# A change to a kernel

A Trainium2 kernel in raw Bass for eight cores. Each change is traced through the code before it is run; then its result is given, and at the end why.

## The inputs

From the reference program:

~~~python
D_MODEL = 2048
BATCH = 4
SEQ = 2048
DEPTH = 2
DEC_BATCH = 32
DEC_SEQ = 1
PAST_LEN = 16384
MIX_WIDTH = D_MODEL
ATTN_WIDTH = MIX_WIDTH // 2
GM_WIDTH = MIX_WIDTH - ATTN_WIDTH
HEAD_DIM = 64
N_HEADS = ATTN_WIDTH // HEAD_DIM
N_KV_HEADS = N_HEADS // 4
GQA_GROUP = N_HEADS // N_KV_HEADS
WINDOW = 128
ROPE_THETA = 10000.0
CHUNK = 128
GM_HEADS = 8
GM_HD = GM_WIDTH // GM_HEADS
D_FF = 11 * D_MODEL // 4
CONV_W = 3
KV_WIDTH = N_KV_HEADS * HEAD_DIM
IN_COLS = ATTN_WIDTH + 2 * KV_WIDTH + 2 * GM_WIDTH
EPS = 1e-6
NEG = -1e30
def setup_inputs(seed: int = 0) -> dict:
    key = jax.random.key(seed)
    ks = jax.random.split(key, 24)
    nrm = lambda k, shape, s: jax.random.normal(k, shape, dtype=jnp.float32) * s
    D = D_MODEL
    return {
        "x_prompt": nrm(ks[0], (BATCH, SEQ, D), 1.0),
        "x_sample": nrm(ks[1], (DEC_BATCH, DEC_SEQ, D), 1.0),
        "cache_k": nrm(ks[2], (DEPTH, DEC_BATCH, WINDOW, N_KV_HEADS, HEAD_DIM), 1.0),
        "cache_v": nrm(ks[3], (DEPTH, DEC_BATCH, WINDOW, N_KV_HEADS, HEAD_DIM), 1.0),
        "state_conv": nrm(ks[4], (DEPTH, DEC_BATCH, CONV_W - 1, D_FF), 1.0),
        "c_prompt": nrm(ks[5], (BATCH, D), 1.0),
        "c_sample": nrm(ks[6], (DEC_BATCH, D), 1.0),
        "w_ada": nrm(ks[7], (DEPTH, D, 6 * D), 0.3 * D ** -0.5),
        "b_ada": nrm(ks[8], (DEPTH, 6 * D), 0.02),
        "g_norm1": 1.0 + nrm(ks[9], (DEPTH, D), 0.02),
        "g_norm2": 1.0 + nrm(ks[10], (DEPTH, D), 0.02),
        "w_in": nrm(ks[11], (DEPTH, D, IN_COLS), D ** -0.5),
        "gm_gain": 1.0 + nrm(ks[12], (DEPTH, GM_WIDTH), 0.02),
        "gm_ws": nrm(ks[13], (DEPTH, GM_HEADS, CHUNK, CHUNK), CHUNK ** -0.5),
        "gm_bs": 1.0 + nrm(ks[14], (DEPTH, GM_HEADS, CHUNK), 0.02),
        "sinks": nrm(ks[15], (DEPTH, N_HEADS), 1.0),
        "w_out": nrm(ks[16], (DEPTH, MIX_WIDTH, D), MIX_WIDTH ** -0.5),
        "w_gate": nrm(ks[17], (DEPTH, D, D_FF), D ** -0.5),
        "w_up": nrm(ks[18], (DEPTH, D, D_FF), D ** -0.5),
        "conv_w": nrm(ks[19], (DEPTH, CONV_W, D_FF), CONV_W ** -0.5),
        "conv_b": nrm(ks[20], (DEPTH, D_FF), 0.02),
        "w_down": nrm(ks[21], (DEPTH, D_FF, D), D_FF ** -0.5),
        "g_final": 1.0 + nrm(ks[22], (D,), 0.02),
    }
~~~

## The kernel

This version passes the check below. Parts that the changes do not touch are left out, as marked.

~~~python
import contextlib
import numpy as np
import concourse.bass as bass
import concourse.mybir as mybir
from concourse.bass_utils import run_bass_kernel_spmd
F32 = mybir.dt.float32
BF16 = mybir.dt.bfloat16
AF = mybir.ActivationFunctionType
ALU = mybir.AluOpType
AX = mybir.AxisListType
D = 2048
NCH = 16
DFF = 5632
NFF = 44
SG = 4
C0 = 124
X0 = 252
PC = 1408
HW = PC - C0 + SG
XW = PC - X0 + SG
PAST = 16384
# ... lines 22 to 28 stand in the diff
    return list(zip(cut[:-1], cut[1:]))
TABLE = [("cT", 80), ("b", 192), ("g", 80), ("cw", 264), ("cb", 88), ("sk", 32), ("skr", 4), ("w00", 16), ("flag", 1),
# ... lines 31 to 45 left out
def slab_list():
    out = [("ada", 0, j) for j in FIRST]
# ... lines 48 to 62 stand in the diff
                out += [("dn", l, fc // 4 - 1, (fc % 4) // 2)]
            if l == 0:
# ... lines 65 to 69 left out
SLABS = slab_list()
SLAB = {k: s for s, k in enumerate(SLABS)}
class Counts:
    def __init__(self, nc, es, noted):
        self.nc, self.es, self.noted = nc, es, noted
# ... lines 75 to 80 left out
    def up(self, name, key=None, by=1):
        sem = self.sem(name)
        self.n[name] += by
        self.now[name, key] = self.n[name]
        return sem, by
    def at(self, name, key=None):
        sem = self.sem(name)
# ... lines 88 to 99 stand in the diff
    return home, before
def emit(nc, es, noted):
    def din(name, shape):
        return nc.dram_tensor(name, list(shape), F32, kind="ExternalInput").ap()
    def dout(name, shape):
        return nc.dram_tensor(name, list(shape), F32, kind="ExternalOutput").ap()
    w_all = din("w_all", [len(SLABS), 128, 4096])
    x0_d = din("x0", [128, NCH, X0 - C0])
    x_d = din("x", [128, NCH, XW])
# ... lines 109 to 114 left out
    wsT_d = din("wsT", [2, 128, 8 * 128])
    gain_d = din("gain", [2, 1024])
# ... lines 117 to 121 left out
    gmvs_o = dout("gmvs", [2, SG, 1024])
    akeep_o = dout("akeep", [2, 128, NFF * 6])
# ... lines 124 to 135 stand in the diff
    tableb = sb("tableb_s", [128, TABBW], BF16)
    scT = sb("scT", [128, NCH, 5], BF16)
# ... lines 138 to 141 left out
    eps = sb("eps", [128, 1])
    sacc = sb("sacc", [128, NCH, SG])
# ... lines 144 to 149 stand in the diff
    def tabb(name, a=0, b=None):
        o, w = TABB[name]
        return tableb[:, o + a:o + (w if b is None else b)]
    ident, ones, mean = tabb("ident"), tabb("ones"), tabb("mean")
    bank = [es.enter_context(nc.psum_tensor("P%d" % i, [128, 512], F32)) for i in range(8)]
# ... lines 155 to 157 left out
    busy = [("banks", None)] * 8
    at_bank = {}
    def nxt():
        b = turn[0]
        turn[0] = (b + 1) % around[0]
        return b
    home, before = slab_homes(noted)
    nth = [1 + home[:s].count(home[s]) for s in range(len(SLABS))]
    finished = [0]
    def done(s, name, key):
        T.now["order", s] = finished[0]
        T.now["done", s] = (name, key)
        finished[0] += 1
# ... lines 171 to 176 stand in the diff
    def slab(s, k):
        return ring[home[s]][:, :].rearrange("p (k n) -> p k n", k=k)
    hc = lambda g: g - C0
    xc = lambda g: g - X0
    def pe_ada(l, j):
        s = SLAB["ada", l, j]
        b = nxt()
        at_bank["ada", l, j] = b
        pe_slab(s)
        pe.wait_ge(*at(*busy[b]))
        v = slab(s, 16)
        for q in range(2):
            for c in range(NCH):
                ins = pe.matmul(bank[b][:, q * 8:q * 8 + 5], v[:, c, q * 128:(q + 1) * 128], scT[:, c, :], start=(c == 0),
                                stop=(c == NCH - 1))
        ins.then_inc(*up("ada_mm", (l, j)))
        done(s, "ada_mm", (l, j))
        busy[b] = ("ada_add", (l, j))
    def dve_ada(l, j):
        b = at_bank["ada", l, j]
        dve.wait_ge(*at("ada_mm", (l, j)))
        dve.tensor_tensor(out=modT[:, l, 2 * j:2 * j + 2, :],
                          in0=bank[b][:, 0:16].rearrange("p (q n) -> p q n", q=2)[:, :, 0:5],
                          in1=tab("b", l * 96 + 2 * j, l * 96 + 2 * j + 2).unsqueeze(2).to_broadcast([128, 2, 5]),
                          op=ALU.add).then_inc(*up("ada_add", (l, j)))
    def dve_gain(l, pi):
        off = 16 if pi == 0 else 64
# ... lines 204 to 229 left out
        for name, key in ready:
# ... lines 231 to 248 left out
        busy[q] = ("nrm_sqrt", (nm, n))
# ... lines 250 to 265 left out
        for name, key in h_free:
# ... lines 267 to 302 left out
        for name, key in h_free:
# ... lines 304 to 318 left out
    def prologue():
# ... lines 320 to 394 left out
        def pe_side():
            pe.wait_ge(*at("scT"))
            pe.wait_ge(*at("tableb_in"))
            around[0] = 4
            for k, j in enumerate(FIRST):
                pe_ada(0, j)
                if k < 4:
                    for n in range(nt):
                        pe_mean(nt * k + n)
            around[0] = 8
# ... lines 405 to 415 left out
        def dve_side():
            dve.memset(sacc[:, :, :], 0.0).then_inc(*up("banks"))
            dve.memset(eps[:, :], EPS).then_inc(*up("eps"))
            dve.wait_ge(*at("table_in"))
            dve.tensor_scalar(out=nsk[:, :], in0=tab("sk"), scalar1=-1.0, scalar2=None, op0=ALU.mult).then_inc(*up("nsk", 0))
            dve.tensor_scalar(out=nskr[:, :], in0=tab("skr"), scalar1=-1.0, scalar2=None, op0=ALU.mult).then_inc(
                *up("nsk", 1))
            for j in FIRST[:FREE]:
                dve_ada(0, j)
            for n in range(nt):
                norm_dve_root(nm, n)
            for k in range(8):
                for j in FIRST[max(2 * k, FREE):2 * k + 2]:
                    dve_ada(0, j)
                dve_pair(k)
        def pool_side():
            pool.dma_start(out=tableb[:, :], in_=tableb_d).then_inc(*up("tableb_in", None, 16))
# ... lines 433 to 438 stand in the diff
        kb0, qb0, o0 = L["kb"], L["qb"], L["o0"]
        qh = 128 * qb0 - 4
        NK = 11 - kb0
        kvs = list(range(kb0, 11)) + ["small"]
        qs = list(range(qb0, 11)) + ["small"]
        nq = len(qs)
        WX = PC + SG - o0
        offs = [0]
        def mem(name, shape, dt=F32):
            size = int(np.prod(shape[1:])) * (4 if dt == F32 else 2)
            t = place("%s_%d" % (name, l), offs[0], shape, dt)
            offs[0] += -(-size // 32) * 32
            return t
# ... lines 452 to 455 left out
        kb = [mem("kb%d" % i, [128, 128], BF16) for i in range(2)]
# ... lines 457 to 471 left out
        o_out = offs[0]
        PT = [mem("PT%d" % i, [128, 8, 128], BF16) for i in range(2)]
# ... lines 474 to 481 stand in the diff
            if b != "small":
                return b - 1
            return 10 + l + (1 if kind == "q" else 0)
        def rows(b):
            return 8 if b == "small" else 128
        def pe_kv(p, n):
# ... lines 488 to 494 left out
            pe.wait_ge(*at(*busy[q]))
# ... lines 496 to 536 left out
        def pe_qtr(p, n):
# ... lines 538 to 541 left out
            src = qb[n % 2]
# ... lines 543 to 612 left out
        def pe_values(p, n):
# ... lines 614 to 630 left out
            else:
                pe.wait_ge(*at("p_T", (l, p, n, 0)))
                pe.wait_ge(*at("p_Td", (l, p, n, 1)))
                for i in range(2):
                    for par in range(2):
                        for kc in range(2):
                            ins = pe.matmul(bank[q][64 * par:64 * par + 64, i * 256:(i + 1) * 256],
                                            V[:, qs[n] - 1 - kb0 + kc, i * 64:(i + 1) * 64],
                                            PT[i][:, par * 4 + kc * 2:par * 4 + kc * 2 + 2, :], start=(kc == 0),
# ... lines 640 to 645 stand in the diff
                pe_slab(SLAB["kv", l, p])
                for t in range(len(kvs) + 1):
# ... lines 648 to 653 left out
                for t in range(nq + 4):
                    if t < nq:
                        pe_q(p, t)
                    if 0 <= t - 2 < nq:
# ... lines 658 to 663 stand in the diff
                        pe_ada(0, ada[8 * p + t - 1][2])
                    if 0 <= t - 2 < nq:
                        pe_scores(p, t - 2)
            around[0] = 8
        def act_exp(p, n):
            if qs[n] == "small":
# ... lines 670 to 672 left out
                act.activation(out=Ps[:, :], in_=bank[q][0:64, 0:136], func=AF.Exp, bias=s[0:64, 1, 0:1], scale=0.125,
                               accum_out=s[0:64, 3, 0:1]).then_inc(*up("exp", (l, p, n, 1)))
# ... lines 675 to 715 left out
        def act_o(p, n):
# ... lines 717 to 719 left out
            src = bank[q][:, 0:512].rearrange("p (c n) -> p c n", c=4)
            if b == "small":
                src = bank[q][:, 0:32].rearrange("p (c n) -> p c n", c=4)
# ... lines 723 to 726 left out
            else:
                act.activation(out=actA[:, 4 * p:4 * p + 4, ac(128 * b):ac(128 * b) + 128], in_=src,
                               func=AF.Copy).then_inc(*up("o_T", (l, p, n)))
        def act_kv(p, n):
# ... lines 731 to 735 left out
            if b in (10, "small"):
                f = vf if b == 10 else vs_
                act.activation(out=f[0:R, :], in_=bank[q][0:R, 128:256], func=AF.Copy).then_inc(*up("v_f32", (l, p, n)))
            act.activation(out=dst, in_=bank[q][0:R, 128:256], func=AF.Copy).then_inc(*up("v_copy", (l, p, n)))
        def act_kT(p, n):
            b = kvs[n]
            R = rows(b)
            q = at_bank["ktr", p, n]
            act.wait_ge(*at("k_tr", (l, p, n)))
# ... lines 745 to 750 stand in the diff
            for p in range(2):
                if p:
                    act.wait_ge(*at("pv_mm", (l, p - 1, nq - 1)))
# ... lines 754 to 759 left out
                for t in range(nq + 4):
                    if 0 <= t - 3 < nq:
                        act_exp(p, t - 3)
                    if 0 <= t - 2 < nq:
# ... lines 764 to 769 stand in the diff
            x = src.rearrange("p (h a f) -> p h a f", h=nh, a=2)
            cb = tab("cos", ri * 32, ri * 32 + 32)[0:R, :].unsqueeze(1).to_broadcast([R, 2 * nh, 32])
# ... lines 772 to 778 left out
            dve.tensor_tensor(out=b[:, :, 1, :], in0=x[:, :, 0, :], in1=sn, op=ALU.mult).then_inc(*up("rope_t", key))
            dve.wait_ge(*at("rope_t", key))
            return dve.tensor_tensor(out=dst, in0=a, in1=tb[0:R, 0:64 * nh], op=ALU.add)
        def dve_small_h():
            dve.wait_ge(*at("h_act", (nm, len(TILES[nm]) - 1, 3)))
# ... lines 784 to 829 left out
        def dve_small_q(p):
            n = nq - 1
            q = at_bank["qtr", p, n]
            src = bankb[q][0:64, 0:64].rearrange("p (i r) -> p i r", i=2)
# ... lines 834 to 897 left out
        def dve_pT(p, n):
# ... lines 899 to 902 left out
            if n:
                dve.wait_ge(*at("pv_mm", (l, p, n - 1)))
            else:
# ... lines 906 to 911 stand in the diff
            dve.memset(Qz[:, :, :], 0.0).then_inc(*up("Qz_zero", l))
            for p in range(2):
# ... lines 914 to 917 left out
                for t in range(nq + 4):
# ... lines 919 to 926 left out
                    if 0 <= t - 3 < nq:
# ... lines 928 to 936 stand in the diff
                elif l:
                    pool.wait_ge(*at("down_mm", (0, 10, 15, 2)))
                    pool.wait_ge(*at("keep_out", 0))
                pool.dma_start(out=cK[:, :, :].rearrange("p k n -> p (k n)"), in_=ckT_d[l, p]).then_inc(
                    *up("cache_in", (l, p, 0), 16))
                pool.dma_start(out=cV[:, :, :].rearrange("p k n -> p (k n)"), in_=cv_d[l, p]).then_inc(
                    *up("cache_in", (l, p), 16))
# ... lines 944 to 949 stand in the diff
                sp.wait_ge(*at("k_f32", (l, p, n10)))
                sp.dma_start(out=kwin_o[l, :, cols], in_=kf[:, :]).then_inc(*up("kv_out", (l, p, 0), 16))
                sp.wait_ge(*at("v_f32", (l, p, n10)))
                sp.dma_start(out=vwin_o[l, :, cols], in_=vf[:, :]).then_inc(*up("kv_out", (l, p, 1), 16))
                sp.wait_ge(*at("k_f32", (l, p, nsm)))
                sp.dma_start(out=kws_o[l, :, 127, cols], in_=ks_[4:8, :]).then_inc(*up("kv_out", (l, p, 2), 16))
# ... lines 956 to 962 stand in the diff
        dve.wait_ge(*at(*wait))
        ins = dve.scalar_tensor_tensor(out=xT[:, m, xc(a):xc(a) + p], in0=bank[b][:, 0:p],
                                       scalar=modT[:, l, gate + m, 0:1], in1=xT[:, m, xc(a):xc(a) + p], op0=ALU.mult,
                                       op1=ALU.add)
        if z == PC + SG:
            ins = dve.tensor_copy(out=sacc[:, m, :], in_=bank[b][:, p:w])
        ins.then_inc(*up(*mark))
    def dve_samples(l, gate, wait, key):
        dve.wait_ge(*at(*wait))
        dve.tensor_tensor(out=sacc[:, :, :], in0=sacc[:, :, :], in1=modT[:, l, gate:gate + 16, 1:5], op=ALU.mult).then_inc(
            *up("x_s1", key))
        dve.wait_ge(*at("x_s1", key))
        dve.tensor_tensor(out=xT[:, :, xc(PC):xc(PC) + SG], in0=xT[:, :, xc(PC):xc(PC) + SG], in1=sacc[:, :, :],
                          op=ALU.add).then_inc(*up("x_s2", key))
    def pe_out(l, kind, act_of, order, tiles, extra):
        seen = []
        o0 = LAYER[l]["o0"]
        for n, (j, ti) in enumerate(order):
# ... lines 981 to 986 left out
            for mi in range(4):
# ... lines 988 to 990 left out
                pe.wait_ge(*at(*busy[b]))
# ... lines 992 to 994 left out
                ins.then_inc(*up("out_mm", (l, kind, m, ti)))
# ... lines 996 to 1064 stand in the diff
                pe_slab(s)
            v = slab(s, 16)
            for ti, (a, z) in enumerate(tiles):
                q = nxt()
                at_bank["u", h, ti] = q
                pe.wait_ge(*at(*busy[q]))
                for c in range(NCH):
                    ins = pe.matmul(bank[q][:, 0:z - a], v[:, c, (h % 2) * 128:(h % 2) * 128 + 128], hT[:, c, hc(a):hc(z)],
                                    start=(c == 0), stop=(c == NCH - 1))
# ... lines 1074 to 1081 stand in the diff
                at_bank["sg", h, x] = q
                pe.wait_ge(*at(*busy[q]))
# ... lines 1084 to 1180 stand in the diff
            for h in range(8):
# ... lines 1182 to 1204 stand in the diff
            for n in [NG - 1, NG - 2] + list(range(NG - 2)):
                b = groups[n]
# ... lines 1207 to 1211 left out
                else:
                    ins = dve.scalar_tensor_tensor(out=Gall[:, :, n, :], in0=Gall[:, :, n, :], scalar=rstd[:, n, 1:2],
                                                   in1=gain[:, :].rearrange("p (h c) -> p h c", h=8), op0=ALU.mult,
# ... lines 1215 to 1243 stand in the diff
                    norm_dve_root(nm2, ti - 1)
                    norm_dve_apply(nm2, ti - 1, [("u_mm", (l, 7, 2))])
# ... lines 1246 to 1269 stand in the diff
        f0 = L["f0"]
        fw = lambda g: g - f0
        tiles = pairs(L["fcut"])
# ... lines 1273 to 1306 left out
        def pe_side():
            for fc in range(NFF):
# ... lines 1309 to 1311 left out
                dn = downs(fc)
# ... lines 1313 to 1385 left out
            dve_into_x(l, 80, m, at_bank["dn", g, m, ti], *tiles[ti], ("down_mm", (l, g, m, ti)),
                       ("down_add", (l, g, m, ti)))
# ... lines 1388 to 1474 left out
        def pool_side():
            for key in SLABS[SLAB["gu", l, 0]:SLAB["dn", l, 10, 1] + 1]:
                pool_slab(SLAB[key])
        def sp_side():
# ... lines 1479 to 1482 left out
            sp.dma_start(out=skeep_o[l], in_=st[:, 1, :, :].rearrange("p f s -> p (f s)")).then_inc(
                *up("keep_out", (l, 0), 16))
            for k in range(4):
                sp.dma_start(out=kws_o[l, k, 0:127, :], in_=cache_k[l, k, 1:128, :]).then_inc(*up("keep_out", (l, 1, k), 16))
                sp.dma_start(out=vws_o[l, k, 0:127, :], in_=cache_v[l, k, 1:128, :]).then_inc(*up("keep_out", (l, 2, k), 16))
            sp.wait_ge(*at("akeep", (l, NFF - 1)))
            sp.dma_start(out=akeep_o[l], in_=akeep[:, :, :].rearrange("p f s -> p (f s)")).then_inc(*up("keep_out", l, 16))
            if l == 1:
                for n, (a, z) in enumerate(tiles):
                    for c4 in range(4):
                        sp.wait_ge(*at("fin_y", (n, c4)))
                        sp.dma_start(out=y_o[:, 4 * c4:4 * c4 + 4, a - f0:z - f0],
                                     in_=xT[:, 4 * c4:4 * c4 + 4, xc(a):xc(z)]).then_inc(*up("y_out", (n, c4), 16))
                sp.wait_ge(*at("y_out", (2, 3)))
                sp.wait_ge(*at("keep_out", 1))
# ... lines 1498 to 1510 stand in the diff
    first = bass.Bass("TRN2", target_bir_lowering=False)
    with contextlib.ExitStack() as es:
        noted = emit(first, es, None)
# ... lines 1514 to 1524 left out
def _slab(key, w):
    kind, l = key[0], key[1]
# ... lines 1527 to 1558 left out
    for s, key in enumerate(SLABS):
# ... lines 1560 to 1580 left out
    def putb(name, a, rows=128):
# ... lines 1582 to 1601 left out
        bi, half = ci // 2, ci % 2
# ... lines 1603 to 1643 left out
    R = res.results
# ... lines 1645 to 1653 left out
        bi, half = ci // 2, ci % 2
# ... lines 1655 to 1671 left out
~~~

## The check

Each version is built for the chip and then run in the instruction-level simulator with its race detector on. The run must end, and the outputs must be finite and agree with the reference within bounds. A version can fail by a data race, a semaphore race, a deadlock, NaN or inf, wrong values, a read of memory that it has not written, or a refusal by the build. The simulator fills memory that was never written with NaN and refuses most reads of bytes that still belong to an earlier tile. The race detector takes semaphore waits and drains, with what follows from them, as order. Queue order serves between TensorE's matmuls and transposes, except in the row-tile case below; on another engine it does not order a compute instruction's write after an earlier compute instruction's read, whatever the distance. It also counts as data races, when nothing orders them, two engines on one PSUM bank and 32-partition quadrant, reads included; two matmuls from different row tiles of one tiling mode into one bank and quadrant; and two Pool instructions in which different Q7 cores both read or both write the same 16 partitions, the cores being counted from each operand's start partition. A wait on an engine's compute instruction covers its earlier compute instructions. Most reads of SBUF or PSUM bytes last written under another tensor's name are refused, padding included.

## Change 1, to the kernel above

~~~diff
--- before.py
+++ after.py
@@ -22,7 +22,9 @@
 EPS = 1e-6
 NEG = -1e30
 NS = 4
+FAR = 2
 REGION = 48000
+AWAY = 3
 LAYER = [dict(kb=1, qb=2, o0=252, n0=252, f0=254, cut=[252, 639, 1026, 1412], fcut=[254, 639, 1026, 1412]),
          dict(kb=2, qb=3, o0=382, n0=382, f0=384, cut=[382, 727, 1070, 1412], fcut=[384, 727, 1070, 1412])]
 def pairs(cut):
@@ -48,15 +50,13 @@
     for l in range(2):
         rest = [("ada", 0, j) for j in range(16, 48)] if l == 0 else []
         for p in range(2):
-            out += [("kv", l, p), ("q", l, p, 0), ("q", l, p, 1)]
+            out += [("kv", l, p), ("q", l, p, 0), ("q", l, p, 1), ("gv", l, p, 0), ("gv", l, p, 1)]
             out += rest[8 * p:8 * p + 8]
-        out += [("oa", l, j) for j in range(4)]
-        for ps in range(2):
-            out += [("gv", l, ps, 0), ("gv", l, ps, 1)]
-            out += rest[16 + 4 * ps:20 + 4 * ps]
         for i in range(4):
-            out += [("u", l, i)] + rest[24 + 2 * i:26 + 2 * i]
-        out += [("og", l, j) for j in range(4)]
+            out += [("u", l, i)] + rest[16 + i:17 + i]
+        for j in range(4):
+            out += [("oa", l, j)] + rest[20 + 2 * j:22 + 2 * j]
+        out += [("og", l, j) for j in range(4)] + rest[28:32]
         for fc in range(NFF):
             out += [("gu", l, fc)]
             if fc >= 4 and fc % 2 == 0:
@@ -88,12 +88,21 @@
         return sem, (self.noted[name, key] if self.noted is not None else 1)
 def slab_homes(noted):
     home, before = [], []
-    inside = [None] * NS
-    for s in range(len(SLABS)):
+    inside = [None] * (NS + 2 * FAR)
+    for s, key in enumerate(SLABS):
+        l, homes = key[1], range(NS)
+        if key in [("gu", 0, 0), ("gu", 1, 0)]:
+            inside[NS:NS + FAR] = [s] * FAR
+        elif key in [("kv", 0, 0), ("kv", 1, 0)]:
+            inside[NS + FAR:] = [s] * FAR
+        elif SLAB["gu", l, 2] <= s < SLAB["dn", l, 10, 0]:
+            homes = range(NS + FAR)
+        elif SLAB["kv", l, 0] < s < SLAB["u", l, 0]:
+            homes = list(range(NS)) + [NS + FAR, NS + FAR + 1]
         if noted is None:
             q = s % NS
         else:
-            q = min(range(NS), key=lambda i: -1 if inside[i] is None else noted["order", inside[i]])
+            q = min(homes, key=lambda i: -1 if inside[i] is None else noted["order", inside[i]])
         home.append(q)
         before.append(inside[q])
         inside[q] = s
@@ -124,12 +133,15 @@
     skeep_o = dout("skeep", [2, 128, NFF * 4])
     kws_o = dout("kws", [2, 4, 128, 256])
     vws_o = dout("vws", [2, 4, 128, 256])
+    x_keep = nc.dram_tensor("x_keep", [128, NCH - AWAY, XW], F32, kind="Internal").ap()
     T = Counts(nc, es, noted)
     up, at = T.up, T.at
     pe, act, dve, pool, sp = nc.tensor, nc.scalar, nc.vector, nc.gpsimd, nc.sync
     def sb(name, shape, dt=F32):
         return es.enter_context(nc.sbuf_tensor(name, list(shape), dt))
+    x_at = -(-nc.sbuf_base // 32) * 32
     xT = sb("xT", [128, NCH, XW])
+    print("XT", x_at, xT)
     hT = sb("hT", [128, NCH, HW], BF16)
     ring = [sb("ring%d" % i, [128, 4096], BF16) for i in range(NS)]
     table = sb("table_s", [128, TABW])
@@ -144,6 +156,12 @@
     stage0 = -(-nc.sbuf_base // 32) * 32
     def place(name, off, shape, dt=F32):
         return nc.alloc_sbuf_tensor_at(name, list(shape), dt, offset=stage0 + off)
+    ring += [place("far%d" % i, 22432 + 8192 * i, [128, 4096], BF16) for i in range(FAR)]
+    def place_away(name, off, shape, dt=F32):
+        size = int(np.prod(shape[1:])) * (4 if dt == F32 else 2)
+        assert off + size <= (NCH - AWAY) * XW * 4
+        return nc.alloc_sbuf_tensor_at(name, list(shape), dt, offset=x_at + AWAY * XW * 4 + off)
+    ring += [place_away("away%d" % i, 8192 * i, [128, 4096], BF16) for i in range(FAR)]
     def tab(name, a=0, b=None):
         o, w = TAB[name]
         return table[:, o + a:o + (w if b is None else b)]
@@ -171,6 +189,8 @@
     def pool_slab(s):
         if before[s] is not None:
             pool.wait_ge(*(at(*noted["done", before[s]]) if noted is not None else at("ada_mm", 0)))
+        if home[s] >= NS + FAR and before[s] == SLAB["kv", 1, 0]:
+            pool.wait_ge(*at("x_kept", 2))
         pool.dma_start(out=ring[home[s]][:, :], in_=w_all[s]).then_inc(T.sem("slab%d_in" % home[s]), 16)
     def pe_slab(s):
         pe.wait_ge(T.sem("slab%d_in" % home[s]), 16 * nth[s])
@@ -433,6 +453,31 @@
             for j in FIRST:
                 pool_slab(SLAB["ada", 0, j])
         sp_side(), pe_side(), act_side(), dve_side(), pool_side()
+    ACTA = 29440
+    def mixing_memory(l):
+        groups = list(range(LAYER[l]["kb"], 11)) + ["s"]
+        NG = len(groups)
+        off = [8192 * FAR]
+        def mem(name, shape, dt=F32):
+            size = int(np.prod(shape[1:])) * (4 if dt == F32 else 2)
+            t = place_away("%s_%d" % (name, l), off[0], shape, dt)
+            off[0] += -(-size // 32) * 32
+            return t
+        M = dict(groups=groups, NG=NG, ggf=mem("ggf", [128, 1024]), ggs=mem("ggs", [SG, 1024]), gain=mem("gain_t", [128, 1024]),
+                 wraw=mem("wraw", [128, 8, 128]))
+        M["rows"] = off[0] // (4 * XW)
+        M.update(wm=mem("wm", [128, 8, 128], BF16), junk=mem("junk", [128, 512], BF16), ssq=mem("ssq", [128, NG, 2]),
+                 rstd=mem("rstd", [128, NG, 2]), wsd=mem("wsd", [SG, 8, SG], BF16),
+                 Gall=mem("Gall", [128, 8, NG, 128], BF16))
+        def gelu(ps, n):
+            b = groups[n]
+            if b == "s":
+                return M["ggs"][0:SG, ps * 512:ps * 512 + 512]
+            if b == 10:
+                return M["ggf"][:, ps * 512:ps * 512 + 512]
+            return M["Gall"][:, 4 * ps:4 * ps + 4, n, :]
+        M["gelu"] = gelu
+        return M
     def attention(l):
         nm = (l, 0)
         L = LAYER[l]
@@ -474,8 +519,10 @@
         offs[0], o_end = o_out, offs[0]
         kf, ks_, vf, vs_ = [mem("st_" + c, [128, 128]) for c in ("kf", "ks", "vf", "vs")]
         offs[0] = o_end
-        actA = mem("actA", [128, 8, WX], BF16)
-        assert offs[0] <= REGION, offs[0]
+        assert offs[0] <= ACTA, offs[0]
+        actA = place("actA_%d" % l, ACTA, [128, 8, WX], BF16)
+        M = mixing_memory(l)
+        NG = M["NG"]
         ac = lambda g: g - o0
         ada = [("ada", 0, j) for j in range(16, 32)] if l == 0 else []
         def rope_index(kind, b):
@@ -640,6 +687,25 @@
                                             stop=(kc == 1))
             ins.then_inc(*up("pv_mm", (l, p, n)))
             busy[q] = ("o_T", (l, p, n))
+        def pe_gv(ps, n):
+            b = M["groups"][n]
+            R = SG if b == "s" else 128
+            q = nxt()
+            at_bank["gv", ps, n] = q
+            pe.wait_ge(*at(*busy[q]))
+            g0 = hc(PC) if b == "s" else hc(128 * b)
+            for half in range(2):
+                s = SLAB["gv", l, ps, half]
+                if n == 0:
+                    pe_slab(s)
+                v = slab(s, 8)
+                for c in range(8):
+                    ins = pe.matmul(bank[q][0:R, :], hT[:, 8 * half + c, g0:g0 + R], v[:, c, :],
+                                    start=(half == 0 and c == 0), stop=(half == 1 and c == 7))
+                if n == NG - 1:
+                    done(s, "gv_mm", (l, ps, n))
+            ins.then_inc(*up("gv_mm", (l, ps, n)))
+            busy[q] = ("gv_gelu", (l, ps, n))
         def pe_side():
             around[0], turn[0] = 6, 0
             for p in range(2):
@@ -658,6 +724,8 @@
                         pe_qtr(p, t - 2)
                     if 0 <= t - 4 < nq:
                         pe_values(p, t - 4)
+                    if 0 <= t - 3 < NG:
+                        pe_gv(p, t - 3)
                     if 0 <= t - 3 < nq:
                         pe_ptr(p, t - 3)
                     if ada and 1 <= t <= 8:
@@ -745,6 +813,15 @@
             dst = ksm[:, :, :] if b == "small" else KT[:, :, (b - kb0) * 128:(b - kb0 + 1) * 128]
             act.activation(out=dst, in_=bankb[q][:, 0:256].rearrange("p (i n) -> p i n", i=2)[:, :, 0:R],
                            func=AF.Copy).then_inc(*up("k_T", (l, p, n)))
+        def act_gelu(ps, n):
+            R = SG if M["groups"][n] == "s" else 128
+            act.wait_ge(*at("gv_mm", (l, ps, n)))
+            if l and n == ps == 0:
+                act.wait_ge(*at("x_kept", 2))
+            src = bank[at_bank["gv", ps, n]][0:R, :]
+            if M["groups"][n] not in (10, "s"):
+                src = src.rearrange("p (h c) -> p h c", h=4)
+            act.activation(out=M["gelu"](ps, n), in_=src, func=AF.Gelu_apprx_tanh).then_inc(*up("gv_gelu", (l, ps, n)))
         def act_side():
             if l:
                 act.wait_ge(*at("keep_out", 0))
@@ -764,6 +841,8 @@
                         act_qT(p, t - 2)
                     if 0 <= t - 4 < nq:
                         act_o(p, t - 4)
+                    if 0 <= t - 3 < NG:
+                        act_gelu(p, t - 3)
                     if 0 <= t - 3 < nq:
                         act_pT(p, t - 3)
         def dve_rope(key, src, dst, nh, R, ri):
@@ -906,6 +985,20 @@
                 dve.wait_ge(*at("kv_out", (l, p)))
             dve.tensor_copy(out=PT[1][:, :, :].rearrange("p c n -> p (c n)"), in_=bankb[q][:, :]).then_inc(
                 *up("p_Td", (l, p, n, 1)))
+        def dve_gv(ps, n):
+            b = M["groups"][n]
+            R = SG if b == "s" else 128
+            g = M["gelu"](ps, n)
+            flat = b in (10, "s")
+            dve.wait_ge(*at("gv_gelu", (l, ps, n)))
+            if n == ps == 0:
+                dve.memset(M["ssq"][:, :, :], 0.0).then_inc(*up("gv_zero", l))
+                dve.wait_ge(*at("gv_zero", l))
+            else:
+                dve.wait_ge(*at("gv_ssq", (l, ps, n - 1) if n else (l, ps - 1, NG - 1)))
+            o = M["junk"][0:R, :] if flat else M["junk"][0:R, :].rearrange("p (h c) -> p h c", h=4)
+            dve.scalar_tensor_tensor(out=o, in0=g, scalar=1.0, in1=g, op0=ALU.mult, op1=ALU.mult,
+                                     accum_out=M["ssq"][0:R, n, ps:ps + 1]).then_inc(*up("gv_ssq", (l, ps, n)))
         def dve_side():
             if l:
                 dve.wait_ge(*at("keep_out", 0))
@@ -928,9 +1021,11 @@
                         dve_pT(p, t - 3)
                     if ada and 1 <= t <= 8:
                         dve_ada(0, ada[8 * p + t - 1][2])
+                    if 0 <= t - 3 < NG:
+                        dve_gv(p, t - 3)
         def pool_side():
             for p in range(2):
-                for key in [("kv", l, p), ("q", l, p, 0), ("q", l, p, 1)]:
+                for key in [("kv", l, p), ("q", l, p, 0), ("q", l, p, 1), ("gv", l, p, 0), ("gv", l, p, 1)]:
                     pool_slab(SLAB[key])
                 if p:
                     pool.wait_ge(*at("pv_mm", (l, p - 1, nq - 1)))
@@ -944,6 +1039,9 @@
                 for key in ada[8 * p:8 * p + 8]:
                     pool_slab(SLAB[key])
         def sp_side():
+            sp.wait_ge(*(at("x_kept", 2) if l else at("h_small", 0)))
+            sp.dma_start(out=M["wraw"][:, :, :].rearrange("p h n -> p (h n)"), in_=wsT_d[l]).then_inc(*up("gm_in", (l, 0), 16))
+            sp.dma_start(out=M["gain"][:, :], in_=gain_d[l:l + 1, :].to_broadcast([128, 1024])).then_inc(*up("gm_in", l, 16))
             for p in range(2):
                 n10, nsm = len(kvs) - 2, len(kvs) - 1
                 cols = slice(128 * p, 128 * p + 128)
@@ -956,7 +1054,7 @@
                 sp.wait_ge(*at("v_f32", (l, p, nsm)))
                 sp.dma_start(out=vws_o[l, :, 127, cols], in_=vs_[4:8, :]).then_inc(*up("kv_out", (l, p), 16))
         pe_side(), act_side(), dve_side(), pool_side(), sp_side()
-        return actA, qs
+        return actA, qs, M
     def dve_into_x(l, gate, m, b, a, z, wait, mark):
         w = z - a
         p = w - SG if z == PC + SG else w
@@ -996,69 +1094,25 @@
                 busy[b] = ("out_add", (l, kind, m, ti))
             done(s, "out_mm", (l, kind, m, ti))
             extra(n)
-    def out_attention(l, actA, nq):
-        tiles = pairs(LAYER[l]["cut"])
-        order = [(j, ti) for j in range(4) for ti in range(3)]
-        def pe_side():
-            for p in range(2):
-                pe.wait_ge(*at("o_T", (l, p, nq - 1)))
-            pe_out(l, "oa", lambda k, a, z: actA[:, k, a:z], order, tiles, lambda n: None)
-        def dve_side():
-            dve.wait_ge(*at("ada_add", (l, 23)))
-            dve.wait_ge(*at("ada_add", (l, 16)))
-            if l == 1:
-                dve.wait_ge(*at("h_act", ((1, 0), 2, 3)))
-            for j, ti in order:
-                for mi in range(4):
-                    m = 4 * j + mi
-                    dve_into_x(l, 32, m, at_bank["oa", m, ti], *tiles[ti], ("out_mm", (l, "oa", m, ti)),
-                               ("out_add", (l, "oa", m, ti)))
-            dve_samples(l, 32, ("out_add", (l, "oa", 15, 2)), (l, "oa"))
-        def pool_side():
-            for j in range(4):
-                pool_slab(SLAB["oa", l, j])
-        pe_side(), dve_side(), pool_side()
-    def gated_mlp(l, nm2):
+    def gated_mlp(l, nm2, actA, nq, M):
         L = LAYER[l]
         gb0, qb0, o0 = L["kb"], L["qb"], L["o0"]
         nh = 128 * qb0 - o0
-        groups = list(range(gb0, 11)) + ["s"]
-        NG = len(groups)
+        groups, NG = M["groups"], M["NG"]
         WX = PC + SG - o0
         ac = lambda g: g - o0
         tiles = pairs(L["cut"])
         ada = [("ada", 0, j) for j in range(32, 48)] if l == 0 else []
-        chunk = -(-2 * WX // 32) * 32
-        head = NG * 256
-        Gall = place("Gall_%d" % l, 2 * chunk, [128, 8, NG, 128], BF16)
-        A = [place("A%d_%d" % (h, l), chunk * h if h < 2 else 2 * chunk + head * (h - 2), [128, WX], BF16)
-             for h in range(8)]
-        off = [2 * chunk + head * 8]
-        def mem(name, shape, dt=F32):
-            size = int(np.prod(shape[1:])) * (4 if dt == F32 else 2)
-            t = place("%s_%d" % (name, l), off[0], shape, dt)
-            off[0] += -(-size // 32) * 32
-            return t
-        wm = mem("wm", [128, 8, 128], BF16)
-        gain = mem("gain_t", [128, 1024])
-        ggf = mem("ggf", [128, 1024])
-        ggs = mem("ggs", [SG, 1024])
-        wraw = place("wraw_%d" % l, off[0] - 8192, [128, 8, 128])
-        junk = mem("junk", [128, 512], BF16)
-        ssq = mem("ssq", [128, NG, 2])
-        rstd = mem("rstd", [128, NG, 2])
-        wsd = mem("wsd", [SG, 8, SG], BF16)
-        assert off[0] <= REGION
+        A = [place("A%d_%d" % (h, l), -(-2 * WX // 32) * 32 * h, [128, WX], BF16) for h in range(8)]
+        wm, gain, ggf, ggs, wraw, ssq, rstd, wsd, Gall = (M[k] for k in ("wm", "gain", "ggf", "ggs", "wraw", "ssq", "rstd",
+                                                                       "wsd", "Gall"))
+        AHEAD = 3
+        rows = AWAY + M["rows"]
         banks_s = [list(range(qb0, qb0 + 4)), list(range(qb0 + 4, qb0 + 8)), list(range(qb0 + 8, 11))]
+        order_a = [(j, ti) for j in range(4) for ti in range(3)]
+        order_g = [(j, ti) for ti in range(3) for j in range(4)]
         def grows(b):
             return SG if b == "s" else 128
-        def gelu_to(ps, n):
-            b = groups[n]
-            if b == "s":
-                return ggs[0:SG, ps * 512:ps * 512 + 512]
-            if b == 10:
-                return ggf[:, ps * 512:ps * 512 + 512]
-            return Gall[:, 4 * ps:4 * ps + 4, n, :]
         def pe_u(h):
             s = SLAB["u", l, h // 2]
             if h % 2 == 0:
@@ -1074,8 +1128,8 @@
                 ins.then_inc(*up("u_mm", (l, h, ti)))
                 busy[q] = ("u_gelu", (l, h, ti))
             done(s, "u_mm", (l, h, 2))
-            if ada:
-                pe_ada(0, ada[8 + h][2])
+            if ada and h % 2:
+                pe_ada(0, ada[h // 2][2])
         def pe_spatial(h):
             for x, blocks in enumerate(banks_s):
                 q = nxt()
@@ -1084,97 +1138,85 @@
                 for k, b in enumerate(blocks):
                     o = bank[q][:, k * 128:(k + 1) * 128]
                     pe.matmul(o, sel(h), tabb("bs", l * 128, l * 128 + 128)[0:8, :], start=True, stop=False)
-                    ins = pe.matmul(o, Gall[:, h, b - gb0, :], wm[:, h, :], start=False, stop=True)
+                    ins = pe.matmul(o, M["Gall"][:, h, b - gb0, :], M["wm"][:, h, :], start=False, stop=True)
                 if x == 2:
                     o = bank[q][:, 256:256 + nh]
                     pe.matmul(o, sel(h), tabb("bs", l * 128 + 128 - nh, l * 128 + 128)[0:8, :], start=True, stop=False)
-                    pe.matmul(o, Gall[:, h, 0, :], wm[:, h, 128 - nh:128], start=False, stop=True)
+                    pe.matmul(o, M["Gall"][:, h, 0, :], M["wm"][:, h, 128 - nh:128], start=False, stop=True)
                     o = bank[q][:, 264:264 + SG]
                     pe.matmul(o, sel(h), tabb("bs", l * 128, l * 128 + 1)[0:8, :].to_broadcast([8, SG]), start=True,
                               stop=False)
-                    ins = pe.matmul(o, Gall[0:SG, h, NG - 1, :], wsd[:, h, :], start=False, stop=True)
+                    ins = pe.matmul(o, M["Gall"][0:SG, h, NG - 1, :], M["wsd"][:, h, :], start=False, stop=True)
                 ins.then_inc(*up("sg_mm", (l, h, x)))
                 busy[q] = ("sg_gate", (l, h, x))
         def pe_side():
-            for ps in range(2):
-                for n, b in enumerate(groups):
-                    R = grows(b)
-                    q = nxt()
-                    at_bank["gv", ps, n] = q
-                    pe.wait_ge(*at(*busy[q]))
-                    g0 = hc(PC) if b == "s" else hc(128 * b)
-                    for half in range(2):
-                        s = SLAB["gv", l, ps, half]
-                        if n == 0:
-                            pe_slab(s)
-                        v = slab(s, 8)
-                        for c in range(8):
-                            ins = pe.matmul(bank[q][0:R, :], hT[:, 8 * half + c, g0:g0 + R], v[:, c, :],
-                                            start=(half == 0 and c == 0), stop=(half == 1 and c == 7))
-                        if n == NG - 1:
-                            done(s, "gv_mm", (l, ps, n))
-                    ins.then_inc(*up("gv_mm", (l, ps, n)))
-                    busy[q] = ("gv_gelu", (l, ps, n))
-                    if ada and n % 2 == 1 and n < 8:
-                        pe_ada(0, ada[4 * ps + n // 2][2])
-            for h in range(9):
-                if h < 8:
-                    pe_u(h)
-                if h == 1:
+            for t in range(8 + AHEAD):
+                if t < 8:
+                    pe_u(t)
+                if t == AHEAD:
                     pe.wait_ge(*at("gv_norm", (l, NG - 3)))
                     pe.wait_ge(*at("gv_cast", (l, NG - 2)))
                     pe.wait_ge(*at("wsd", l))
                     pe.wait_ge(*at("wm", l))
-                if h:
-                    pe_spatial(h - 1)
-            pe.wait_ge(*at("sg_gate", (l, 7, 2)))
-            order = [(j, ti) for ti in range(3) for j in range(4)]
-            def beside(n):
+                if t >= AHEAD:
+                    pe_spatial(t - AHEAD)
+            def beside_a(n):
+                if ada and n % 3 == 2:
+                    for k in range(2):
+                        pe_ada(0, ada[4 + 2 * (n // 3) + k][2])
+            def beside_g(n):
+                if ada and n < 4:
+                    pe_ada(0, ada[12 + n][2])
                 if n == 7:
                     norm_pe(nm2, 0)
-            pe_out(l, "og", lambda k, a, z: A[k][:, a:z], order, tiles, beside)
+            for p in range(2):
+                pe.wait_ge(*at("o_T", (l, p, nq - 1)))
+            pe_out(l, "oa", lambda k, a, z: actA[:, k, a:z], order_a, tiles, beside_a)
+            pe.wait_ge(*at("sg_gate", (l, 7, 2)))
+            pe_out(l, "og", lambda k, a, z: A[k][:, a:z], order_g, tiles, beside_g)
             norm_pe(nm2, 1)
             norm_pe(nm2, 2)
         def sel(h):
             return ident[0:8, h:h + 1].to_broadcast([8, 128])
         def act_side():
-            for ps in range(2):
-                for n, b in enumerate(groups):
-                    R = grows(b)
-                    q = at_bank["gv", ps, n]
-                    act.wait_ge(*at("gv_mm", (l, ps, n)))
-                    if ps == 0 and b == 10:
-                        act.wait_ge(*at("wm", l))
-                    g = gelu_to(ps, n)
-                    src = bank[q][0:R, :]
-                    if b not in (10, "s"):
-                        src = src.rearrange("p (h c) -> p h c", h=4)
-                    act.activation(out=g, in_=src, func=AF.Gelu_apprx_tanh).then_inc(*up("gv_gelu", (l, ps, n)))
             act.wait_ge(*at("gv_sum", l))
             act.activation(out=rstd[:, :, 1], in_=rstd[:, :, 0], func=AF.Sqrt, bias=eps[:, 0:1],
                            scale=1.0 / 1024).then_inc(*up("gv_sqrt", l))
-            for n in (NG - 1, NG - 2):
-                R = grows(groups[n])
-                act.wait_ge(*at("gv_norm", (l, n)))
-                f = ggf if groups[n] == 10 else ggs
-                act.activation(out=Gall[0:R, :, n, :], in_=f[0:R, :].rearrange("p (h c) -> p h c", h=8),
-                               func=AF.Copy).then_inc(*up("gv_cast", (l, n)))
             for h in range(8):
+                if h == 1:
+                    for n in (NG - 1, NG - 2):
+                        R = grows(groups[n])
+                        act.wait_ge(*at("gv_norm", (l, n)))
+                        f = ggf if groups[n] == 10 else ggs
+                        act.activation(out=Gall[0:R, :, n, :], in_=f[0:R, :].rearrange("p (h c) -> p h c", h=8),
+                                       func=AF.Copy).then_inc(*up("gv_cast", (l, n)))
                 for ti, (a, z) in enumerate(tiles):
                     act.wait_ge(*at("u_mm", (l, h, ti)))
-                    if h >= 2 and ti == 0:
-                        act.wait_ge(*at("sg_mm", (l, h - 2, 2)))
-                    elif ti == 0:
-                        act.wait_ge(*at("out_mm", (l, "oa", 15, 2)))
+                    if h == ti == 0:
+                        act.wait_ge(*at("pv_mm", (l, 1, nq - 1)))
                     act.activation(out=A[h][:, ac(a):ac(z)], in_=bank[at_bank["u", h, ti]][:, 0:z - a],
                                    func=AF.Gelu_apprx_tanh).then_inc(*up("u_gelu", (l, h, ti)))
             for n in range(3):
-                ready = [("out_add", (l, "og", 15, n))] + ([("x_s2", (l, "og"))] if n == 2 else [("gm_out", (l, NG - 2))])
+                ready = [("out_add", (l, "og", 15, n))] + ([("x_s2", (l, "og"))] if n == 2 else [])
                 norm_act_stats(nm2, n, ready)
                 norm_act_root(nm2, n)
                 norm_act_apply(nm2, n, [("u_mm", (l, 7, 2))] if n == 0 else [])
+        def dve_gate(h):
+            for x, blocks in enumerate(banks_s):
+                q = at_bank["sg", h, x]
+                dve.wait_ge(*at("sg_mm", (l, h, x)))
+                dve.wait_ge(*at("u_gelu", (l, h, 2)))
+                if blocks:
+                    c0, c1 = ac(128 * blocks[0]), ac(128 * blocks[-1] + 128)
+                    ins = dve.tensor_tensor(out=A[h][:, c0:c1], in0=bank[q][:, 0:c1 - c0], in1=A[h][:, c0:c1], op=ALU.mult)
+                if x == 2:
+                    dve.tensor_tensor(out=A[h][:, 0:nh], in0=bank[q][:, 256:256 + nh], in1=A[h][:, 0:nh], op=ALU.mult)
+                    ins = dve.tensor_tensor(out=A[h][:, ac(PC):ac(PC) + SG], in0=bank[q][:, 264:264 + SG],
+                                            in1=A[h][:, ac(PC):ac(PC) + SG], op=ALU.mult)
+                ins.then_inc(*up("sg_gate", (l, h, x)))
         def dve_side():
-            m = 0
+            dve.wait_ge(*at("gv_ssq", (l, 1, NG - 1)))
+            dve.tensor_tensor(out=rstd[:, :, 0], in0=ssq[:, :, 0], in1=ssq[:, :, 1], op=ALU.add).then_inc(*up("gv_sum", l))
             dve.wait_ge(*at("gm_in", l))
             dve.tensor_tensor(out=wm[:, :, :], in0=wraw[:, :, :], in1=tabb("tri").unsqueeze(1).to_broadcast([128, 8, 128]),
                               op=ALU.mult).then_inc(*up("wm", l))
@@ -1182,23 +1224,6 @@
                 ins = dve.tensor_scalar(out=wsd[:, h, :], in0=ident[0:SG, 0:SG],
                                         scalar1=tab("w00", l * 8 + h, l * 8 + h + 1)[0:SG, :], scalar2=None, op0=ALU.mult)
             ins.then_inc(*up("wsd", l))
-            dve.memset(ssq[:, :, :], 0.0).then_inc(*up("gv_zero", l))
-            dve.wait_ge(*at("gv_zero", l))
-            for ps in range(2):
-                for n, b in enumerate(groups):
-                    R = grows(b)
-                    g = gelu_to(ps, n)
-                    flat = b in (10, "s")
-                    dve.wait_ge(*at("gv_gelu", (l, ps, n)))
-                    o = junk[0:R, :] if flat else junk[0:R, :].rearrange("p (h c) -> p h c", h=4)
-                    if n or ps:
-                        dve.wait_ge(*at("gv_ssq", (l, ps, n - 1) if n else (l, ps - 1, NG - 1)))
-                    dve.scalar_tensor_tensor(out=o, in0=g, scalar=1.0, in1=g, op0=ALU.mult, op1=ALU.mult,
-                                             accum_out=ssq[0:R, n, ps:ps + 1]).then_inc(*up("gv_ssq", (l, ps, n)))
-                    if ada and n % 2 == 1 and n < 8:
-                        dve_ada(0, ada[4 * ps + n // 2][2])
-            dve.wait_ge(*at("gv_ssq", (l, 1, NG - 1)))
-            dve.tensor_tensor(out=rstd[:, :, 0], in0=ssq[:, :, 0], in1=ssq[:, :, 1], op=ALU.add).then_inc(*up("gv_sum", l))
             dve.wait_ge(*at("gv_sqrt", l))
             dve.reciprocal(out=rstd[:, :, 1], in_=rstd[:, :, 1]).then_inc(*up("gv_rstd", l))
             dve.wait_ge(*at("gv_rstd", l))
@@ -1215,29 +1240,34 @@
                                                    op1=ALU.mult)
                 ins.then_inc(*up("gv_norm", (l, n)))
             if ada:
-                dve_ada(0, ada[8][2])
+                dve_ada(0, ada[0][2])
             for h in range(8):
-                if ada and h < 7:
-                    dve_ada(0, ada[9 + h][2])
-                for x, blocks in enumerate(banks_s):
-                    q = at_bank["sg", h, x]
-                    dve.wait_ge(*at("sg_mm", (l, h, x)))
-                    dve.wait_ge(*at("u_gelu", (l, h, 2)))
-                    if blocks:
-                        c0, c1 = ac(128 * blocks[0]), ac(128 * blocks[-1] + 128)
-                        ins = dve.tensor_tensor(out=A[h][:, c0:c1], in0=bank[q][:, 0:c1 - c0], in1=A[h][:, c0:c1],
-                                                op=ALU.mult)
-                    if x == 2:
-                        dve.tensor_tensor(out=A[h][:, 0:nh], in0=bank[q][:, 256:256 + nh], in1=A[h][:, 0:nh], op=ALU.mult)
-                        ins = dve.tensor_tensor(out=A[h][:, ac(PC):ac(PC) + SG], in0=bank[q][:, 264:264 + SG],
-                                                in1=A[h][:, ac(PC):ac(PC) + SG], op=ALU.mult)
-                    ins.then_inc(*up("sg_gate", (l, h, x)))
+                if ada and h % 2 == 0 and h // 2 + 1 < 4:
+                    dve_ada(0, ada[h // 2 + 1][2])
+                dve_gate(h)
+            if l == 0:
+                dve.wait_ge(*at("ada_add", (l, 23)))
+            else:
+                dve.wait_ge(*at("h_act", ((1, 0), 2, 3)))
+            for n, (j, ti) in enumerate(order_a):
+                for mi in range(4):
+                    m = 4 * j + mi
+                    if ti == 0 and m in (AWAY, rows):
+                        dve.wait_ge(*at("x_back%d" % (m > AWAY), l))
+                    dve_into_x(l, 32, m, at_bank["oa", m, ti], *tiles[ti], ("out_mm", (l, "oa", m, ti)),
+                               ("out_add", (l, "oa", m, ti)))
+                if ada and n % 3 == 2:
+                    for k in range(2):
+                        dve_ada(0, ada[4 + 2 * (n // 3) + k][2])
+            dve_samples(l, 32, ("out_add", (l, "oa", 15, 2)), (l, "oa"))
             dve_gain(l, 1)
             dve.wait_ge(*at("x_s2", (l, "oa")))
             for ti in range(3):
                 for m in range(16):
                     dve_into_x(l, 32, m, at_bank["og", m, ti], *tiles[ti], ("out_mm", (l, "og", m, ti)),
                                ("out_add", (l, "og", m, ti)))
+                    if ada and ti == 0 and m % 4 == 3:
+                        dve_ada(0, ada[12 + m // 4][2])
                 if ti == 2:
                     dve_samples(l, 32, ("out_add", (l, "og", 15, 2)), (l, "og"))
                 if ti:
@@ -1246,24 +1276,22 @@
             norm_dve_root(nm2, 2)
             norm_dve_apply(nm2, 2, [])
         def pool_side():
-            for ps in range(2):
-                for half in range(2):
-                    pool_slab(SLAB["gv", l, ps, half])
-                for key in ada[4 * ps:4 * ps + 4]:
-                    pool_slab(SLAB[key])
-            for i in range(4):
-                pool_slab(SLAB["u", l, i])
-                for key in ada[8 + 2 * i:10 + 2 * i]:
-                    pool_slab(SLAB[key])
-            for j in range(4):
-                pool_slab(SLAB["og", l, j])
+            for key in SLABS[SLAB["u", l, 0]:SLAB["gu", l, 0]]:
+                pool_slab(SLAB[key])
         def sp_side():
-            sp.wait_ge(*at("out_mm", (l, "oa", 15, 2)))
-            sp.dma_start(out=wraw[:, :, :].rearrange("p h n -> p (h n)"), in_=wsT_d[l]).then_inc(*up("gm_in", (l, 0), 16))
-            sp.dma_start(out=gain[:, :], in_=gain_d[l:l + 1, :].to_broadcast([128, 1024])).then_inc(*up("gm_in", l, 16))
             for n, f, o in ((NG - 1, ggs, gmvs_o), (NG - 2, ggf, gmv_o)):
                 sp.wait_ge(*at("gv_norm", (l, n)))
                 sp.dma_start(out=o[l], in_=f[:, :]).then_inc(*up("gm_out", (l, n), 16))
+            sp.wait_ge(*at("gm_out", (l, NG - 2)))
+            sp.wait_ge(*at("gv_cast", (l, NG - 2)))
+            sp.wait_ge(*at("gv_norm", (l, NG - 3)))
+            sp.wait_ge(*at("u_mm", (l, 0, 0)))
+            for m, end, done_by in ((AWAY, rows, None), (rows, NCH, ("sg_mm", (l, 7, 2)))):
+                if done_by:
+                    sp.wait_ge(*at(*done_by))
+                src = x_keep[:, m - AWAY:end - AWAY, xc(o0):XW] if l else x_d[:, m:end, :]
+                sp.dma_start(out=xT[:, m:end, xc(o0):XW] if l else xT[:, m:end, :], in_=src).then_inc(
+                    *up("x_back%d" % (m > AWAY), l, 16))
         pe_side(), act_side(), dve_side(), pool_side(), sp_side()
     def channel_mlp(l, nm2, nm_next):
         L = LAYER[l]
@@ -1498,13 +1526,16 @@
                 sp.wait_ge(*at("kv_out", (1, 1)))
                 sp.wait_ge(*at("gm_out", (1, 8)))
             else:
-                sp.wait_ge(*at("down_mm", (0, 10, 15, 2)))
+                for ti, (a, z) in enumerate(tiles):
+                    a = max(a, LAYER[1]["o0"])
+                    sp.wait_ge(*at("x_s2", (l, "dn", 10)) if ti == 2 else at("down_add", (l, 10, 15, ti)))
+                    sp.dma_start(out=x_keep[:, :, xc(a):xc(z)], in_=xT[:, AWAY:NCH, xc(a):xc(z)]).then_inc(
+                        *up("x_kept", ti, 16))
         pe_side(), act_side(), dve_side(), pool_side(), sp_side()
     prologue()
     for l in range(2):
-        actA, qs = attention(l)
-        out_attention(l, actA, len(qs))
-        gated_mlp(l, (l, 1))
+        actA, qs, M = attention(l)
+        gated_mlp(l, (l, 1), actA, len(qs), M)
         channel_mlp(l, (l, 1), (l + 1, 0))
     return T.now
 def build():
~~~

### Trace

1. The diff in order.
 - Constants `FAR = 2`, `AWAY = 3`.
 - `slab_list`: gv slabs move into attention, u goes before oa, ada slabs are redistributed.
 - `slab_homes`: homes 4-5 (far) and 6-7 (away), seeded with `gu` or `kv` slabs.
 - New DRAM `x_keep`; `place_away` aliases xT rows 3..15; ring gains four entries; `pool_slab` gains an `x_kept` wait.
 - `mixing_memory` places ggf, ggs, gain, wraw, wm, junk, ssq, rstd, wsd and Gall in xT's bytes; actA is fixed at 29440.
 - `pe_gv`, `act_gelu`, `dve_gv` are added to attention's loops; SP's wraw and gain loads move to the start of attention.
 - `out_attention` is folded into `gated_mlp`; u runs three heads ahead; A sits at stage offset 0; SP restores xT (`x_back0`, `x_back1`).
 - `channel_mlp(0)` on SP saves xT into `x_keep` (`x_kept`).

2. Space. XW = 1408-252+4 = 1160, so a row is 4640 bytes and rows 3..15 hold 60320. For l=0: slabs 16384, ggf to 20480, ggs to 24576, gain to 28672, wraw to 32768; `rows` = 32768//4640 = 7. Then wm to 34816, junk to 35840, ssq to 35936, rstd to 36032, wsd to 36096, and Gall (8*11*128*2 = 22528) to 58624. That fits. actA: 29440 + 8*1160*2 = 48000, exactly REGION. A: 8*2336 = 18688, below actA. The far slabs end at 38816; what `channel_mlp` places there is left out.

3. Loop bounds. For l=0, nq = 10 and NG = 11; `range(nq + 4)` ends at t=13, so `t - 3` reaches 10 and every group is visited. For l=1, nq = 9, NG = 10, and the last index is 9. DVE uses the same bound. Within one t, DVE runs `dve_ada` before `dve_gv` while PE issues gv first; both have ready producers (ACT's gelu, PE's ada), so no cycle closes there.

4. Does A overwrite live attention memory? ACT's first u gelu waits `at("pv_mm", (l, 1, nq - 1))`. That matmul follows every earlier PE read, and the k/v staging DMAs are covered by `dve.wait_ge(*at("kv_out", (l, p)))` ahead of PT's write. oa still reads actA, but actA starts at 29440, beyond 18688. Closed.

5. Could the u/spatial pipeline deadlock? PE order: u0, u1, ada0, u2, u3, ada1, wait for gv_norm, gv_cast, wsd and wm, spatial0, u4, spatial1, u5, ada2, spatial2. DVE order: norms, ada0, ada1, gate0, gate1, ada2, gate2. ACT inserts the two casts before u1; they need only `gv_norm` of the first two groups. Each wait points backwards. At h=4 DVE takes ada3 before gate4, and PE issues ada3 at u7, before spatial4. Closed.

6. Restoring xT. Rows 3..9 are written after `gm_out`, `gv_cast (l, NG-2)`, `gv_norm (l, NG-3)` and `u_mm (l, 0, 0)`. DVE visits NG-3 last, so gain and wraw are finished; PE has finished every away slab before u0. Rows 10..15 also wait `sg_mm (l, 7, 2)`, covering Gall, wm and wsd. wraw's last 288 bytes lie in row 10, and SP has passed the earlier waits by then. DVE waits `x_back0` at m=3 and `x_back1` at m=10, each with its own semaphore (16, then 32). Closed.

7. Saved columns. Tiles of `fcut` clamped to 382 give 382..639, 639..1026, 1026..1412. The restore reads `xc(o0):XW` = 130..1160, all written. Rows match through `m - AWAY`. `x_kept` is awaited only at its full 48, which needs all three DMAs. The definition of the `x_s2` key `(l, "dn", 10)` is left out.

8. Who orders the first overwrite of xT bytes? In layer 0 SP waits `h_small`, and `dve_small_h` waits `h_act` of the last tile, after the norm. Away slabs wait for `done` of `kv, l, 0`, whose matmuls read hT and so follow the norm. ACT's gelu follows `gv_mm`, which follows the kv loop on PE. In layer 1 the pool and ACT writes keep those dependencies and add `x_kept`.

9. What about SP in layer 1? Its line is `sp.wait_ge(*(at("x_kept", 2) if l else at("h_small", 0)))`, followed at once by the wraw and gain DMAs. `x_kept` 2 says only that the copies xT to `x_keep` have landed. The last copy started on `at("x_s2", (l, "dn", 10))`, the event that completes xT's sample columns. The norm for (1, 0) must read that finished tile too, so its reads start from the same event and run beside the copy.

10. Do the bytes meet? wraw at relative 28672..32768 is xT row 9 (27840..32480) from column 208 on, plus 72 columns of row 10. Gain at 24576..28672 is row 8 (23200..27840) from column 344, plus row 9 up to column 208. Tile 2 of the layer-1 norm starts no later than global 1070, that is xT column 818, reaches 1160, and needs all 16 rows. Row 9, columns 818..1159, is read by the norm and written by the wraw DMA.

11. Could another SP wait close it? SP's stream after the `x_s2` wait is: the copy of tile 2, end of `sp_side`, then attention(1)'s wait and DMA. Nothing from `h_act`, `h_small`, `kv_mm` or any (1, 0) norm event appears. A wait on `x_s2` covers DVE instructions before it, not later norm reads. The Trainium skill (DMA page) treats the completion semaphore as telling that the DMA's own data landed; it does not tell that another engine's read of the same source is over. The suspicion stands: a write after a read, unordered.

12. The left-out norm code cannot remove this: the norm input includes the sample columns written by `x_s2`, and the unchanged norm code contains no new `x_kept` dependency. If the norm happens to be late, the damage would be wrong values as well, but the detector reports the missing order first.

13. Weighing: layer 0 closes on every place checked; space, loop counts, restore order and bank waits close. The fault met is in layer 1, SP's wraw (and gain) DMA into xT rows 8 to 10 beside the (1, 0) norm's reads. It rests on missing order, hence is independent of timing. The forecast is a data race.

Verdict before the run: it fails with a data race (chance of passing: 9 in 100).

### Result

The version deadlocked.

~~~text
DeadlockException: Deadlock detected!
simulate(): machine quiescent with 5 timeline(s) still parked — deadlock:
  Core 0: PE waits for PL, PL waits for PE.
  Core 0: PE is stuck at I-7410 (EventSemaphore, just before kernel.py:210): slab0_in (Sem108) is 256 and must be >= 272. PL I-8682 (DMACopy, kernel.py:194) would add 16, but comes 1 instruction after I-8681, where PL is stuck; 41 more instructions would add to it.
  Core 0: PL is stuck at I-8681 (EventSemaphore, just before kernel.py:194): out_mm (Sem172) is 52 and must be >= 84. PE I-7453 (Matmult, kernel.py:1091) would add 1, but comes 43 instructions after I-7410, where PE is stuck; 139 more instructions would add to it.
  Core 0: ACT is stuck at I-8063 (EventSemaphore, just before kernel.py:256): out_add (Sem173) is 52 and must be >= 64. DVE I-8433 (TensorScalarPtr, kernel.py:1062) would add 1, but comes 3 instructions after I-8430, where DVE is stuck; 139 more instructions would add to it.
  Core 0: DVE is stuck at I-8430 (EventSemaphore, just before kernel.py:218): ada_mm (Sem110) is 44 and must be >= 45. PE I-7443 (Matmult, kernel.py:210) would add 1, but comes 33 instructions after I-7410, where PE is stuck; 51 more instructions would add to it.
  Core 0: SP is stuck at I-21101 (EventSemaphore, just before kernel.py:1508): out_mm (Sem172) is 52 and must be >= 96. PE I-7453 (Matmult, kernel.py:1091) would add 1, but comes 43 instructions after I-7410, where PE is stuck; 139 more instructions would add to it.
~~~

## Trying a fix

PE has `out_mm` at 52: 48 from oa, 4 from og n=0. `beside_g(0)` then calls `pe_ada` for `ada[12]`, the 45th (DVE wants `ada_mm` 45), whose `slab0_in` must reach 272. Pool holds that load until `out_mm` 84 = 48 + 4*9, og slab 0's last use at n=8. The change lists `rest[28:32]` behind four og slabs; these fill all `NS` homes, and `order_g` keeps each until n=8..11. PE and Pool thus wait for each other. The four ada slabs can be loaded and consumed before og; between oa and og, each home is freed sequentially. The race of steps 9 to 11 needs its own cure: layer 1's SP waits for `v_f32` of the small block, which follows the norm through the kv matmuls.

~~~diff
--- before.py
+++ after.py
@@ -57,5 +57,5 @@
         for j in range(4):
             out += [("oa", l, j)] + rest[20 + 2 * j:22 + 2 * j]
-        out += [("og", l, j) for j in range(4)] + rest[28:32]
+        out += rest[28:32] + [("og", l, j) for j in range(4)]
         for fc in range(NFF):
             out += [("gu", l, fc)]
@@ -1041,4 +1041,6 @@
         def sp_side():
             sp.wait_ge(*(at("x_kept", 2) if l else at("h_small", 0)))
+            if l:
+                sp.wait_ge(*at("v_f32", (l, 0, len(kvs) - 1)))
             sp.dma_start(out=M["wraw"][:, :, :].rearrange("p h n -> p (h n)"), in_=wsT_d[l]).then_inc(*up("gm_in", (l, 0), 16))
             sp.dma_start(out=M["gain"][:, :], in_=gain_d[l:l + 1, :].to_broadcast([128, 1024])).then_inc(*up("gm_in", l, 16))
@@ -1166,6 +1168,4 @@
                         pe_ada(0, ada[4 + 2 * (n // 3) + k][2])
             def beside_g(n):
-                if ada and n < 4:
-                    pe_ada(0, ada[12 + n][2])
                 if n == 7:
                     norm_pe(nm2, 0)
@@ -1173,4 +1173,6 @@
                 pe.wait_ge(*at("o_T", (l, p, nq - 1)))
             pe_out(l, "oa", lambda k, a, z: actA[:, k, a:z], order_a, tiles, beside_a)
+            for key in ada[12:16]:
+                pe_ada(0, key[2])
             pe.wait_ge(*at("sg_gate", (l, 7, 2)))
             pe_out(l, "og", lambda k, a, z: A[k][:, a:z], order_g, tiles, beside_g)
@@ -1260,4 +1262,6 @@
                     for k in range(2):
                         dve_ada(0, ada[4 + 2 * (n // 3) + k][2])
+            for key in ada[12:16]:
+                dve_ada(0, key[2])
             dve_samples(l, 32, ("out_add", (l, "oa", 15, 2)), (l, "oa"))
             dve_gain(l, 1)
@@ -1267,6 +1271,4 @@
                     dve_into_x(l, 32, m, at_bank["og", m, ti], *tiles[ti], ("out_mm", (l, "og", m, ti)),
                                ("out_add", (l, "og", m, ti)))
-                    if ada and ti == 0 and m % 4 == 3:
-                        dve_ada(0, ada[12 + m // 4][2])
                 if ti == 2:
                     dve_samples(l, 32, ("out_add", (l, "og", 15, 2)), (l, "og"))
~~~

PE now consumes `ada[12]` to `ada[15]` after oa and before og, in the slab list's order, and DVE adds them at the same place, so none of these four ada loads waits for an og slab. The number of layer 0's ada additions stays 48 and no memory moves. SP's new wait needs only kv work of the first pass, which does not use wraw or gain. The remaining risk is a race in channel_mlp or layer 1, beside left-out lines, since the deadlock stopped the run in layer 0. Chance of passing: 66 in 100.

The patched version passed the check.

The run confirms that the wait cycle is gone; the patched version was not run on a chip. The patch cures it and gives up the last four ada slabs' place beside og. The SP hunk had no run alone: that `v_f32` follows the norm likely holds, but rests on left-out wait lines, and it also holds the loads behind the first kv pass. A wait on `h_act` `((1, 0), 2, 3)` would serve there only if it also covers the norm's DVE reads of `xT`, which the printed lines do not show.

## Why change 1 failed

The rule comes from the code and the message: each wait needs an increment queued behind the other. Before the change, `og` stood last in the layer's mixing slabs and no ada slab followed it, so nothing wanted during `og` was loaded behind a live set. A chip would hang too; the Trainium skill's page on debugging hangs names unsatisfiable semaphore waits as a cause.

The trace in hindsight. Step 5 tested wait order, and only for `u` and the spatial matmuls; no step counted the slabs that are live in the ring. Step 13 also lists bank waits as closed, though no step traced them. No step visited `beside_g` with `pe_out(l, "og", ...)`, yet step 13 declared that layer 0 "closes on every place checked". Walking `slab_list` past the four `og` keys, against `l, homes = key[1], range(NS)` and `order_g`, would have shown a fifth live slab wanted after step 0. The first hunk of the patch and the `beside_g` hunk mark that place.

Steps 9 to 12 named a layer-1 race. No run settles it, because the failing run stopped in layer 0 and the patched version already carries an added SP wait. It looks real from SP's printed waits, though the norm code is left out. The ranking failed because a certain earlier stop was never looked for.

To carry over. When slab loads are reordered through a ring, count for each consumer loop how many slabs stay live at once, and check that no slab is loaded behind a set that fills its permitted homes if the loop needs it before the first slab of that set is released.
